# A change to a kernel

A Trainium2 kernel in Tile for eight cores. Each change is traced through the code before it is run; then its result is given, and at the end why.

## The inputs

From the reference program:

~~~python
D_MODEL = 1024
BATCH = 1
SEQ = 2048
DEPTH = 1
MEM_LEN = 256
CHUNK = 64
EPS = 1e-6
MLSTM_HEADS = 4
MLSTM_W = D_MODEL // 2
MLSTM_HD = MLSTM_W // MLSTM_HEADS
CONV_W = 4
F_BIAS_LO = 3.0
F_BIAS_HI = 6.0
GLA_HEADS = 4
GLA_WV = D_MODEL // 2
GLA_WK = GLA_WV // 2
GLA_DK = GLA_WK // GLA_HEADS
GLA_DV = GLA_WV // GLA_HEADS
GLA_RANK = 16
GLA_TAU = 16.0
XATTN_HEADS = 4
XATTN_HD = D_MODEL // XATTN_HEADS
D_FF = 4 * D_MODEL
IN_SPLITS = [MLSTM_W, MLSTM_W, MLSTM_W, MLSTM_W, MLSTM_HEADS, MLSTM_HEADS,
             GLA_WK, GLA_WK, GLA_WV, GLA_WV, GLA_RANK]
D_IN = sum(IN_SPLITS)
IN_SPLIT_IDX = [int(c) for c in np.cumsum(IN_SPLITS)[:-1]]
MIX_W = MLSTM_W + GLA_WV
kernel_name = 'hybrid_mlstm_gla_block'
_drawn_inputs = setup_float32
def setup_float32(seed: int = 0) -> dict:
    key = jax.random.key(0)
    ks = jax.random.split(key, 24)
    f32 = jnp.float32
    def nrm(k, shape, scale):
        return jax.random.normal(k, shape, f32) * scale
    def gain(k, shape):
        return 1.0 + 0.01 * jax.random.normal(k, shape, f32)
    f_bias = (jnp.linspace(F_BIAS_LO, F_BIAS_HI, MLSTM_HEADS, dtype=f32)[None]
              + nrm(ks[6], (DEPTH, MLSTM_HEADS), 0.01))
    return {
        'x': nrm(ks[0], (BATCH, SEQ, D_MODEL), 1.0),
        'mem': nrm(ks[1], (BATCH, MEM_LEN, D_MODEL), 1.0),
        'mix_norm_g': gain(ks[2], (DEPTH, D_MODEL)),
        'w_in': nrm(ks[3], (DEPTH, D_MODEL, D_IN), D_MODEL ** -0.5),
        'conv_w': nrm(ks[4], (DEPTH, CONV_W, 2 * MLSTM_W), CONV_W ** -0.5),
        'conv_b': nrm(ks[5], (DEPTH, 2 * MLSTM_W), 0.01),
        'mlstm_i_b': nrm(ks[7], (DEPTH, MLSTM_HEADS), 0.1),
        'mlstm_f_b': f_bias,
        'mlstm_norm_g': gain(ks[8], (DEPTH, MLSTM_W)),
        'gla_wa2': nrm(ks[9], (DEPTH, GLA_RANK, GLA_WK), GLA_RANK ** -0.5),
        'gla_ba': nrm(ks[10], (DEPTH, GLA_WK), 0.1),
        'gla_norm_g': gain(ks[11], (DEPTH, GLA_WV)),
        'w_out': nrm(ks[12], (DEPTH, MIX_W, D_MODEL), MIX_W ** -0.5),
        'xattn_norm_g': gain(ks[13], (DEPTH, D_MODEL)),
        'mem_norm_g': gain(ks[14], (DEPTH, D_MODEL)),
        'wq_x': nrm(ks[15], (DEPTH, D_MODEL, D_MODEL), D_MODEL ** -0.5),
        'wk_x': nrm(ks[16], (DEPTH, D_MODEL, D_MODEL), D_MODEL ** -0.5),
        'wv_x': nrm(ks[17], (DEPTH, D_MODEL, D_MODEL), D_MODEL ** -0.5),
        'wo_x': nrm(ks[18], (DEPTH, D_MODEL, D_MODEL), D_MODEL ** -0.5),
        'mlp_norm_g': gain(ks[19], (DEPTH, D_MODEL)),
        'w1': nrm(ks[20], (DEPTH, D_MODEL, D_FF), D_MODEL ** -0.5),
        'w2': nrm(ks[21], (DEPTH, D_FF, D_MODEL), D_FF ** -0.5),
        'final_norm_g': gain(ks[22], (D_MODEL,)),
    }
def setup_float32(seed=0):
    import zlib
    import numpy as np
    out = dict(_drawn_inputs(seed))
    spreads = {}
    factors = {'mix_norm_g': 5.368,
     'conv_b': 64.0,
     'mlstm_i_b': 64.0,
     'mlstm_norm_g': 200.0,
     'gla_ba': 3.067,
     'gla_norm_g': 35.018,
     'xattn_norm_g': 23.447,
     'mem_norm_g': 24.349,
     'mlp_norm_g': 177.225,
     'final_norm_g': 178.351}
    for name, (base, spread) in spreads.items():
        noise = np.random.default_rng([zlib.crc32(name.encode()), seed]).standard_normal(out[name].shape)
        drawn = base * np.exp(spread * noise) if base else spread * noise
        out[name] = __import__('jax').numpy.asarray(drawn.astype(out[name].dtype))
    for name, factor in factors.items():
        out[name] = (out[name] * factor).astype(out[name].dtype)
    return out
def setup_inputs():
    return {k: jnp.asarray(v).astype(jnp.bfloat16) for k, v in setup_float32(0).items()}
~~~

## The kernel

This version passes the check below. Parts that the changes do not touch are left out, as marked.

~~~python
import math
from concourse import mybir
import concourse.bass as bass
A = mybir.AluOpType
AF = mybir.ActivationFunctionType
AX = mybir.AxisListType
BF = mybir.dt.bfloat16
F32 = mybir.dt.float32
H16 = mybir.dt.float16
LN16 = math.log(16.0)
EPS = 1e-6
NEG = -1.0e30
LNC = math.log(0.25 * 128 ** -0.5)
PE = mybir.EngineType.PE
PL = mybir.EngineType.Pool
CORE = ("core_a", "core_b", "hbm")
def input_shard_spec():
    return {
        "wk_x": (None, None, CORE),
        "wv_x": (None, None, CORE),
    }
def kernel(tc, ins, outs):
    nc = tc.nc
    out = outs[0]
    G = [list(range(8))]
    ds = bass.ds
    x = ins["x"][0]
    mem = ins["mem"][0]
    w_in = ins["w_in"][0]
    nc.scalar.preload_act_table_set("natural_log_exp_and_others")
    pid = nc.partition_id()
    with tc.sbuf_pool(name="cst", bufs=1) as cst, \
            tc.sbuf_pool(name="wp", bufs=1) as wp, \
            tc.psum_pool(name="ps", bufs=1) as ps:
        def mm_bank(name):
            return ps.tile([128, 512], F32, name=name, tag="mm", bufs=4)
        def tp_bank(name):
            return ps.tile([128, 8, 128], H16, name=name, tag="tp", bufs=2)
        def sm_bank(name):
            return ps.tile([128, 512], F32, name=name, tag="sm", bufs=2)
        mx_cm = tc.sbuf_pool(name="mix", bufs=1)
        mx_ = mx_cm.__enter__()
        wk = mx_
        DV, AC = mybir.EngineType.DVE, mybir.EngineType.Activation
        ms0 = tc.manual_schedule(engines={PE, PL, DV, AC})
        ms0.__enter__()
        xt = cst.tile([128, 2, 1024], BF, name="xt")
        for t in range(2):
            nc.sync.dma_start(out=xt[:, t, :], in_=x[ds(pid * 256 + t * 128, 128), :])
        xh = mx_.tile([3, 1024], BF, name="xh", tag="wks")
        nc.sync.dma_start(out=xh[:], in_=x[ds((pid * 256 + 2045) % 2048, 3), :])
        ptab = cst.tile([128, 16], F32, name="ptab")
        nc.vector.memset(ptab[:, 0:8], 1.0)
        nc.vector.memset(ptab[:, 8:16], 0.0)
        half = cst.tile([128, 16], F32, name="half")
        nc.vector.memset(half[:], -0.5)
        epsc = cst.tile([128, 1], F32, name="epsc")
        nc.vector.memset(epsc[:], EPS)
        mask01 = mx_.tile([128, 384], H16, name="mask01")
        nc.vector.memset(mask01[:], 1.0)
        ident = cst.tile([128, 128], BF, name="ident")
        nc.gpsimd.memset(ident[:], 1.0)
        nc.gpsimd.affine_select(out=ident[:], in_=ident[:], pattern=[[-1, 128]], compare_op=A.is_equal, fill=0.0,
                                base=0, channel_multiplier=1)
        identh = cst.tile([128, 128], H16, name="identh")
        nc.vector.tensor_copy(identh[:], ident[:])
        identf = cst.tile([128, 128], F32, name="identf")
        nc.vector.tensor_copy(identf[:], ident[:])
        vec = cst.tile([50, 128], BF, name="vec")
        vec2 = cst.tile([32, 128], BF, name="vec2")
        voff = {}
        rows = [0, 0]
        def vload(which, key, ap, n):
            row = rows[which]
            nc.gpsimd.dma_start(out=(vec, vec2)[which][row:row + n, :], in_=ap)
            voff[key] = row + 50 * which
            rows[which] += n
        vload(0, "mixg", ins["mix_norm_g"].rearrange("o (k p) -> (o k) p", p=128), 8)
        vload(0, "ba", ins["gla_ba"].rearrange("o (k p) -> (o k) p", p=128), 2)
        vload(0, "cw", ins["conv_w"][0].rearrange("j (k p) -> (j k) p", p=128), 32)
        vload(0, "cb", ins["conv_b"].rearrange("o (k p) -> (o k) p", p=128), 8)
        W_ga = mx_.tile([128, 8, 16], BF, name="w_ga")
        nc.gpsimd.dma_start(out=W_ga[:], in_=w_in[:, 3592:3608].rearrange("(k p) c -> p k c", p=128))
        ifb = mx_.tile([4, 2], BF, name="ifb")
        nc.gpsimd.dma_start(out=ifb[:, 0:1], in_=ins["mlstm_i_b"].rearrange("o h -> h o"))
        nc.gpsimd.dma_start(out=ifb[:, 1:2], in_=ins["mlstm_f_b"].rearrange("o h -> h o"))
        wa2 = mx_.tile([16, 256], BF, name="wa2")
        nc.gpsimd.dma_start(out=wa2[:], in_=ins["gla_wa2"][0])
        for o in (0, 256):
            nc.gpsimd.affine_select(out=mask01[:, o:o + 128], in_=mask01[:, o:o + 128], pattern=[[1, 128]],
                                    compare_op=A.is_ge, fill=0.0, base=0, channel_multiplier=-1)
        vload(1, "memg", ins["mem_norm_g"].rearrange("o (k p) -> (o k) p", p=128), 8)
        vload(1, "mng", ins["mlstm_norm_g"].rearrange("o (k p) -> (o k) p", p=128), 4)
        vload(1, "gng", ins["gla_norm_g"].rearrange("o (k p) -> (o k) p", p=128), 4)
        vload(1, "xg", ins["xattn_norm_g"].rearrange("o (k p) -> (o k) p", p=128), 8)
        vload(1, "mlpg", ins["mlp_norm_g"].rearrange("o (k p) -> (o k) p", p=128), 8)
        LV = cst.tile([128, 8, 2, 256], H16, name="LV", tag="x1")
        nc.gpsimd.memset(LV[:, 0:6], 0.0)
        RING = 9
        def chunk(name, pieces, shape=None):
            t = wp.tile([128, 8, 512], BF, name=name, tag="ring", bufs=RING)
            v = t if shape is None else t[:].rearrange("p a b -> p (a b)")[:, 0:shape[0] * shape[1]].rearrange(
                "p (a b) -> p a b", a=shape[0])
            for (dst, src) in pieces:
                nc.sync.dma_start(out=v[:, dst[0]:dst[1], :], in_=src)
            return v
        def colchunk(name, w, c0, n, parts=4):
            step = 8 // parts
            return chunk(name, [((i * step, (i + 1) * step),
                                 w[i * step * 128:(i + 1) * step * 128, c0:c0 + n].rearrange("(k p) c -> p k c", p=128))
                                for i in range(parts)], shape=(8, n))
        W_b = colchunk("w_gq_if", w_in, 2048, 264)
        W_mv = colchunk("w_mv", w_in, 1024, 512)
        W_mk = colchunk("w_mk", w_in, 512, 512)
        W_gv = colchunk("w_gv", w_in, 2568, 512)
        W_gk = colchunk("w_gk", w_in, 2312, 256)
        W_mq = colchunk("w_mq", w_in, 0, 512)
        W_mo = colchunk("w_mo", w_in, 1536, 512)
        W_gr = colchunk("w_gr", w_in, 3080, 512)
        memkv = wp.tile([128, 8, 512], BF, name="memkv", tag="ring", bufs=RING)
        memkvf = memkv[:].rearrange("p a b -> p (a b)")
        memt = memkvf[:, 0:2048].rearrange("p (t d) -> p t d", t=2)
        wkv = memkvf[:, 2048:4096].rearrange("p (w k c) -> p w k c", w=2, k=8)
        nc.sync.dma_start(out=memt, in_=mem.rearrange("(t p) d -> p t d", p=128))
        nc.sync.dma_start(out=wkv[:, 0], in_=ins["wk_x"][0].rearrange("(k p) c -> p k c", p=128))
        nc.sync.dma_start(out=wkv[:, 1], in_=ins["wv_x"][0].rearrange("(k p) c -> p k c", p=128))
        fg = cst.tile([128, 1024], BF, name="fg")
        wu = mm_bank("wu")
        for i in range(40):
            nc.tensor.matmul(wu[:, 0:128], lhsT=ident[:], rhs=ident[:], start=True, stop=True)
        pm = cst.tile([128, 8], F32, name="pm")
        nc.vector.tensor_copy(pm[:], ptab[:, ds(8 - pid, 8)])
        ones4 = mx_.tile([4, 128], F32, name="ones4")
        nc.vector.memset(ones4[:], 1.0)
        onesg = mx_.tile([128, 256], F32, name="onesg")
        nc.vector.memset(onesg[:], 1.0)
        gW = mx_.tile([128, 8, 80], BF, name="gW")
        nc.vector.memset(gW[:], 0.0)
        Rt = mx_.tile([128, 256], F32, name="Rt")
        nc.vector.memset(Rt[:], 0.0)
        vA = mx_.tile([128, 2, 4, 129], H16, name="vA")
        nc.vector.memset(vA[:, :, :, 128:129], 1.0)
        Sb = mx_.tile([128, 2, 256], H16, name="Sb")
        nc.vector.memset(Sb[:], 0.0)
        vT = cst.tile([128, 84], F32, name="vT")
        vTb = cst.tile([128, 84], BF, name="vTb")
        def vecT(src, c0, n):
            vps = ps.tile([128, 8, 128], BF, name=f"vps{c0}", tag="tp", bufs=2)
            nc.tensor.transpose(vps[:, 0, 0:n], src[0:n, :], ident[0:n, 0:n])
            nc.vector.tensor_copy(vT[:, c0:c0 + n], vps[:, 0, 0:n])
            nc.vector.tensor_copy(vTb[:, c0:c0 + n], vT[:, c0:c0 + n])
        vecT(vec, 0, 50)
        def vcol(key, i=0):
            return vT[:, voff[key] + i:voff[key] + i + 1]
        def rstd_of(ss, n, scale, name, P=128):
            r = wk.tile([P, n], F32, name=name)
            nc.vector.tensor_scalar(out=r[:], in0=ss, scalar1=scale, scalar2=EPS, op0=A.mult, op1=A.add)
            nc.gpsimd.tensor_tensor(out=r[:], in0=r[:], in1=half[0:P, 0:n], op=A.pow)
            return r
        junk = cst.tile([128, 1024], H16, name="junk")
        def tr_evac(xs, dst, gkey, name, P=128, ks=range(8), nd=5, idt=None, dt=H16):
            tp = ps.tile([128, 8, 128], dt, name=name + "_tp", tag="tp", bufs=2)
            ks = list(ks)
            for k in ks:
                nc.tensor.transpose(tp[:, k, 0:P], xs[:, k * 128:(k + 1) * 128], (identh if idt is None else idt)[0:P, 0:P])
            g0 = voff[gkey]
            k0 = ks[0]
            if nd:
                nc.vector.tensor_tensor(out=dst[:, k0:k0 + nd], in0=tp[:, k0:k0 + nd, 0:P],
                                        in1=vTb[:, g0 + k0:g0 + k0 + nd].unsqueeze(2).to_broadcast([128, nd, P]),
                                        op=A.mult)
            for k in ks[nd:]:
                nc.scalar.activation(dst[:, k], tp[:, k, 0:P], AF.Copy, scale=vT[:, g0 + k:g0 + k + 1])
        def norm_xs(src, name, P=128, sq_dve=False, early=False):
            ss = wk.tile([P, 1], F32, name=name + "_ss")
            xs = wk.tile([P, 1024], H16, name=name + "_xs", tag="xs3" if P == 3 else "xs128", bufs=1 if P == 3 else 2)
            if sq_dve:
                nc.vector.scalar_tensor_tensor(out=xs[:], in0=src, scalar=1.0, in1=src, op0=A.mult, op1=A.mult,
                                               accum_out=ss[:])
            else:
                nc.scalar.activation(junk[0:P, :], src, AF.Square, accum_out=ss[:])
            if early:
                r = wk.tile([P, 1], F32, name=name + "_r")
                nc.scalar.activation(r[:], ss[:], AF.Ln, scale=1.0 / 1024, bias=epsc[0:P, :])
                nc.scalar.activation(r[:], r[:], AF.Exp, scale=-0.5)
            else:
                r = rstd_of(ss[:], 1, 1.0 / 1024, name + "_r", P)
            if P == 3:
                nc.vector.tensor_tensor(out=r[:], in0=r[:], in1=pm[0:3, 0:1], op=A.mult)
            nc.vector.tensor_scalar(out=xs[:], in0=src, scalar1=r[:, 0:1], scalar2=None, op0=A.mult)
            return xs
        hT = mx_.tile([128, 8, 260], H16, name="hT", tag="t4c")
        xss0 = [norm_xs(xt[:, t, :], f"xn{t}", sq_dve=(t == 1), early=True) for t in range(2)]
        xsh = norm_xs(xh[:], "xnh", P=3, early=True)
        for t in range(2):
            tr_evac(xss0[t], hT[:, :, 4 + t * 128:132 + t * 128], "mixg", f"xn{t}")
        tr_evac(xsh, hT[:, :, 1:4], "mixg", "xnh", P=3, nd=8)
        ifbf = mx_.tile([4, 2], F32, name="ifbf")
        nc.vector.tensor_copy(ifbf[:], ifb[:])
        nc.vector.tensor_copy(gW[:, :, 64:80], W_ga[:])
        nc.vector.tensor_copy(gW[:, :, 0:4], W_b[:, :, 0:4])
        nc.vector.tensor_copy(gW[:, :, 32:36], W_b[:, :, 4:8])
        ms0.__exit__(None, None, None)
        EXK = cst.tile([128, 8, 512], H16, name="EXK")
        EXS = mx_.tile([128, 8, 772], H16, name="EXS")
        EXA = mx_.tile([128, 8, 10], F32, name="EXA")
        with tc.collective(replica_groups=G, shared_outs=[EXK[:], EXS[:], EXA[:]], sems=3) as cc:
            semS, semK, semA = cc.sems
            ms = tc.manual_schedule(engines={PE, PL})
            ms.__enter__()
            def conv_proj(W, h, ci, dst, name):
# ... lines 212 to 215 left out
                y = wk.tile([128, 256], F32, name=name + "_y", tag="cy", bufs=2)
# ... lines 217 to 220 left out
                th = wk.tile([128, 256], F32, name=name + "_th", tag="cth", bufs=2)
                ta = nc.scalar.activation(th[:], y[:], AF.Tanh, scale=0.5)
                return ta, nc.vector.scalar_tensor_tensor(out=dst, in0=th[:], scalar=1.0, in1=y[:], op0=A.add, op1=A.mult)
            def pair_proj(W, c0, dst, scale, name):
                u = mm_bank(name + "_u")
                for c in range(2):
                    for k in range(8):
                        nc.tensor.matmul(u[:, c * 256:(c + 1) * 256], lhsT=W[:, k, c0 + c * 128:c0 + (c + 1) * 128],
                                         rhs=hT[:, k, 4:260], start=(k == 0), stop=(k == 7))
                nc.scalar.activation(dst[:].rearrange("p c t -> p (c t)"), u[:], AF.Copy, scale=scale)
            def tok_proj(W, t, name, evac):
                u = mm_bank(name)
                for k in range(8):
                    nc.tensor.matmul(u[:], lhsT=hT[:, k, 4 + t * 128:132 + t * 128], rhs=W[:, k, :], start=(k == 0),
                                     stop=(k == 7))
                evac(u)
            kT = mx_.tile([128, 4, 256], H16, name="kT")
            qT = mx_.tile([128, 4, 256], H16, name="qT")
            gkT = mx_.tile([128, 2, 256], H16, name="gkT")
            gqT = mx_.tile([128, 2, 256], H16, name="gqT")
            gv = mx_.tile([128, 2, 512], H16, name="gv")
            vecT(vec2, 50, 32)
            def mv(t):
                tok_proj(W_mv, t, f"mv{t}", lambda u: nc.scalar.copy(
                    vA[:, t, :, 0:128], u[:].rearrange("p (h e) -> p h e", h=4)))
            def gvp(t):
                tok_proj(W_gv, t, f"gv{t}", lambda u: nc.scalar.copy(gv[:, t, :], u[:]))
            def kproj(h):
                return conv_proj(W_mk, h, 4 + h, kT[:, h, :], f"k{h}")
# ... lines 250 to 252 left out
            gaT = mx_.tile([16, 256], H16, name="gaT")
            nc.scalar.copy(gaT[:], gps[64:80, 0:256])
            irow = mx_.tile([4, 256], F32, name="irow")
            nc.vector.tensor_scalar(out=irow[:], in0=gps[0:4, 0:256], scalar1=ifbf[:, 0:1], scalar2=None, op0=A.add)
            zrow = mx_.tile([4, 256], F32, name="zrow")
# ... lines 258 to 263 left out
            def log_sigmoid(z, shape, name):
                az = wk.tile(shape, F32, name=name + "_a", **({"tag": "garg", "bufs": 2} if shape[0] == 128 else {}))
                nc.scalar.activation(az[:], z, AF.Abs)
                nc.scalar.activation(az[:], az[:], AF.Exp, scale=-1.0)
                nc.scalar.activation(az[:], az[:], AF.Ln, bias=1.0)
                ls = az
                nc.vector.scalar_tensor_tensor(out=ls[:], in0=z, scalar=0.0, in1=az[:], op0=A.min, op1=A.subtract)
                return ls
            lf = log_sigmoid(zrow[:], [4, 256], "lf")
            zg = wk.tile([128, 512], F32, name="zg", tag="garg", bufs=2)
# ... lines 274 to 277 left out
            Frow = mx_.tile([4, 256], F32, name="Frow")
            nc.vector.tensor_tensor_scan(out=Frow[:], data0=onesg[0:4, :], data1=lf[:], initial=0.0, op0=A.mult, op1=A.add)
            nc.vector.tensor_tensor(out=Rt[0:4, :], in0=irow[:], in1=Frow[:], op=A.subtract)
            Arow = mx_.tile([4, 256], F32, name="Arow")
            nc.vector.tensor_tensor_scan(out=Arow[:], data0=Rt[0:4, :], data1=Rt[0:4, :], initial=NEG, op0=A.max,
                                         op1=A.max)
            nAr = mx_.tile([4, 256], F32, name="nAr")
            nc.vector.tensor_scalar(out=nAr[:], in0=Arow[:], scalar1=-1.0, scalar2=None, op0=A.mult)
            NB = mx_.tile([128, 4, 256], F32, name="NB", tag="NB")
            NB2 = mx_.tile([128, 4, 128], F32, name="NB2")
            nAd = nc.dram_tensor("nAd", [1, 4, 256], F32)
# ... lines 289 to 291 left out
            Bc = mx_.tile([128, 2, 256], F32, name="Bc")
# ... lines 293 to 299 left out
            fadiag = mx_.tile([4, 8], F32, name="fadiag")
# ... lines 301 to 306 left out
            mine = mx_.tile([128, 772], H16, name="mine")
            minef = mx_.tile([128, 10], F32, name="minef")
            nc.vector.tensor_copy(minef[:, 0:8], cps[:, 256:264])
            cols = mx_.tile([128, 2, 96], F32, name="cols")
# ... lines 311 to 314 left out
            wcol = mx_.tile([128, 2, 4], F32, name="wcol")
# ... lines 316 to 319 left out
            nc.vector.tensor_copy(minef[:, 8:10], Bc[:, :, 255])
            incA = cc.remote_dma_broadcast_einops(EXA[:], minef[:], remote_sem=semA, repeat="R p f -> S p R f")
            gvp(1)
            kproj(2)
# ... lines 324 to 326 left out
            for half_ in (128, 64, 32):
                n = 128 // half_
                Bv = Bc[:].rearrange("p c (n two s) -> p (c n) two s", two=2, s=half_)
                arg = wk.tile([128, 2 * n, 2, half_], F32, name=f"ga{half_}", tag="garg", bufs=2)
# ... lines 331 to 333 left out
                E = wk.tile([128, 2 * n, 2, half_], H16, name=f"gE{half_}", tag=f"gE{half_}")
# ... lines 335 to 337 left out
            argd = wk.tile([128, 16, 32], F32, name="gad", tag="garg", bufs=2)
# ... lines 339 to 343 left out
            bl16 = mx_.tile([128, 2], F32, name="bl16")
            nc.vector.tensor_scalar(out=bl16[:], in0=minef[:, 8:10], scalar1=1.0 / 16, scalar2=None, op0=A.mult)
            kwT = wk.tile([128, 2, 256], H16, name="kwT")
# ... lines 347 to 349 left out
            kw = wk.tile([128, 2, 2, 128], H16, name="kw", tag="xs3")
# ... lines 351 to 355 left out
            wks = mx_.tile([128, 2, 4, 128], H16, name="wks", tag="wks")
# ... lines 357 to 375 left out
            for hp in range(2):
# ... lines 377 to 384 left out
                else:
                    st_last = nc.vector.tensor_copy(mine[:, hp * 258:(hp + 1) * 258], st[:, 0:258])
            incS = cc.remote_dma_broadcast_einops(EXS[:], mine[:], remote_sem=semS, repeat="R p f -> S p R f")
            for (dst, src) in ((NB2[:], NB[:, :, 128:256]), (NB[:, :, 0:128], NB[:, :, 0:128])):
                nc.gpsimd.affine_select(out=dst, in_=src, pattern=[[0, 4], [1, 128]], compare_op=A.is_ge, fill=NEG,
                                        base=0, channel_multiplier=-1)
            with tc.issue_after(st_act.ins):
                mxs = [norm_xs(memt[:, t, :], f"mn{t}") for t in range(2)]
            cc.wait_inc(semA, incA, acquire=[EXA[:]])
            with tc.issue_after(st_last.ins):
                sc = EXA
                dec = mx_.tile([128, 8, 6], F32, name="dec")
# ... lines 397 to 399 left out
                Gs = mx_.tile([128, 9, 6], F32, name="Gs")
# ... lines 401 to 403 left out
                L = mx_.tile([128, 8, 4], F32, name="L")
                nc.vector.tensor_tensor(out=L[:], in0=sc[:, :, 0:4], in1=sc[:, :, 4:8], op=A.add)
                nc.vector.tensor_tensor(out=L[:], in0=L[:], in1=Gs[:, 1:9, 0:4], op=A.add)
                pneg = mx_.tile([128, 8], F32, name="pneg")
                nc.vector.tensor_scalar(out=pneg[:], in0=pm[:], scalar1=-1.0, scalar2=-NEG, op0=A.add, op1=A.mult)
                nc.vector.tensor_tensor(out=L[:], in0=L[:], in1=pneg[:].unsqueeze(2).to_broadcast([128, 8, 4]), op=A.add)
                m_in = mx_.tile([128, 4], F32, name="m_in")
                nc.vector.reduce_max(out=m_in[:], in_=L[:].rearrange("p j h -> p h j"), axis=AX.X)
                nc.vector.tensor_tensor(out=m_in[:], in0=m_in[:], in1=Gs[:, 0, 0:4], op=A.max)
                wj = mx_.tile([128, 8, 6], F32, name="wj")
# ... lines 414 to 419 left out
            ab = mx_.tile([128, 2, 3, 4], F32, name="ab")
            Ap = mx_.tile([128, 2, 4], F32, name="Ap")
# ... lines 422 to 432 left out
            dg = mx_.tile([128, 7, 6, 128], H16, name="dg")
# ... lines 434 to 444 left out
            with tc.issue_after(eafter.ins):
                for h in range(4):
                    E = wk.tile([128, 384], H16, name=f"E{h}", tag="E", bufs=4)
# ... lines 448 to 450 left out
            tmo = mx_.tile([128, 2, 512], H16, name="tmo")
            ggr = mx_.tile([128, 2, 512], H16, name="ggr")
            def mo_evac(t, u):
                nc.scalar.activation(tmo[:, t, :], u[:], AF.Tanh, scale=0.5)
                nc.vector.tensor_scalar(out=tmo[:, t, :], in0=tmo[:, t, :], scalar1=1.0, scalar2=None, op0=A.add)
            def mo(t):
                tok_proj(W_mo, t, f"mo{t}", lambda u: mo_evac(t, u))
            def gr_evac(t, u):
                th = wk.tile([128, 512], H16, name="grth", tag="grth", bufs=2)
                nc.scalar.activation(th[:], u[:], AF.Tanh, scale=0.5)
                nc.vector.scalar_tensor_tensor(out=ggr[:, t, :], in0=th[:], scalar=1.0, in1=u[:], op0=A.add, op1=A.mult)
            Ps = []
            def scoresT(h):
                sT = mm_bank(f"sT{h}")
                nc.tensor.matmul(sT[:, 0:256], lhsT=kT[:, h, 0:128], rhs=qT[:, h, 0:256], start=True, stop=True)
                nc.tensor.matmul(sT[:, 256:384], lhsT=kT[:, h, 128:256], rhs=qT[:, h, 128:256], start=True, stop=True)
                P = Es[h]
                nc.vector.scalar_tensor_tensor(out=P[:], in0=sT[:, 0:384], scalar=math.exp(LNC), in1=Es[h][:],
                                               op0=A.mult, op1=A.mult)
                Ps.append(P)
# ... lines 471 to 476 left out
            numl = mx_.tile([128, 2, 4, 129], F32, name="numl")
            for h in range(4):
                P = Ps[h]
# ... lines 480 to 487 left out
            for half_ in (128, 64, 32):
                E = gargs[half_]
# ... lines 490 to 498 left out
            Eq = wk.tile([128, 16, 32], BF, name="Eq", tag="gE128")
            nc.scalar.activation(Eq[:], argd[:], AF.Exp, scale=1.0 / 16)
            Ek = wk.tile([128, 16, 32], BF, name="Ek", tag="gE64")
# ... lines 502 to 508 left out
            E0_ = wk.tile([128, 2, 256], H16, name="E0_", tag="gE32")
            nc.scalar.activation(E0_[:], Bc[:], AF.Exp, scale=1.0 / 16)
            q0 = mx_.tile([128, 2, 256], H16, name="q0")
            nc.vector.scalar_tensor_tensor(out=q0[:], in0=E0_[:], scalar=16.0, in1=gqT[:], op0=A.mult, op1=A.mult)
            def hs(tile_, h, a, b):
                p0 = (h % 2) * 64
                return tile_[p0:p0 + 64, h // 2, a:b]
            kw_ = dict(skip_group_check=True)
            PG = mx_.tile([128, 4, 384], H16, name="PG")
            for h in range(4):
                AT = mm_bank(f"AT{h}")
# ... lines 520 to 539 left out
            mT = mx_.tile([128, 8, 256], H16, name="mT", tag="t4a")
            for t in range(2):
                tr_evac(mxs[t], mT[:, :, t * 128:(t + 1) * 128], "memg", f"mn{t}", nd=4)
            mo(1)
            cc.wait_inc(semS, incS, acquire=[EXS[:]])
            Cb = mx_.tile([128, 4, 129], H16, name="Cb")
            cb0 = sm_bank("cb0")
# ... lines 547 to 557 left out
            x1 = cst.tile([128, 2, 1024], F32, name="x1", tag="x1")
            gm0 = voff["mng"]
            gmf = cst.tile([128, 8], F32, name="gmf")
            nc.vector.tensor_scalar(out=gmf[:], in0=vT[:, gm0:gm0 + 8], scalar1=0.5, scalar2=None, op0=A.mult)
            gmh = cst.tile([128, 8], BF, name="gmh")
            nc.vector.tensor_scalar(out=gmh[:], in0=vT[:, gm0:gm0 + 8], scalar1=0.5, scalar2=None, op0=A.mult)
            ys = []
            nums = wk.tile([128, 2, 4, 129], F32, name="nums", tag="NB")
            def ymix(t):
                y = wk.tile([128, 1024], H16, name=f"y{t}", tag="xs128", bufs=2)
# ... lines 568 to 588 left out
                ss = wk.tile([128, 8], F32, name=f"hss{t}")
# ... lines 590 to 594 left out
                rs = wk.tile([128, 8], F32, name=f"hr{t}")
# ... lines 596 to 598 left out
                rd = wk.tile([128, 4], F32, name=f"rd{t}")
# ... lines 600 to 606 left out
                for h in range(4):
                    nc.vector.scalar_tensor_tensor(out=y[:, 512 + h * 128:640 + h * 128],
                                                   in0=og[:, h * 128:(h + 1) * 128], scalar=rs[:, 4 + h:5 + h],
                                                   in1=ggr[:, t, h * 128:(h + 1) * 128], op0=A.mult, op1=A.mult)
                for h in range(4):
                    nc.vector.scalar_tensor_tensor(out=y[:, h * 128:(h + 1) * 128], in0=num[:, h, 0:128],
                                                   scalar=rs[:, h:h + 1], in1=tmo[:, t, h * 128:(h + 1) * 128],
                                                   op0=A.mult, op1=A.mult)
            ymix(0)
            minek = cst.tile([128, 512], H16, name="minek")
            kvp = mm_bank("kvp")
            for k in range(8):
                nc.tensor.matmul(kvp[:, 0:256], lhsT=wkv[:, 0, k, :], rhs=mT[:, k, :], start=(k == 0), stop=(k == 7))
            for t in range(2):
                for k in range(8):
                    nc.tensor.matmul(kvp[:, 256 + t * 128:384 + t * 128], lhsT=mT[:, k, t * 128:(t + 1) * 128],
                                     rhs=wkv[:, 1, k, :], start=(k == 0), stop=(k == 7))
            nc.scalar.copy(minek[:], kvp[:])
            incK = cc.remote_dma_broadcast_einops(EXK[:], minek[:], remote_sem=semK, repeat="R p f -> S p R f")
            tok_proj(W_gr, 1, "gr1", lambda u: gr_evac(1, u))
            ymix(1)
            W_o = [colchunk(f"w_out{i}", ins["w_out"][0], i * 512, 512) for i in range(2)]
            W_q = [colchunk(f"w_q{i}", ins["wq_x"][0], i * 512, 512) for i in range(2)]
            W_xo = [colchunk(f"w_xo{i}", ins["wo_x"][0], i * 512, 512) for i in range(2)]
            W_1 = [colchunk(f"w1_{i}", ins["w1"][0], i * 512, 512) for i in range(8)]
            yT = mx_.tile([128, 2, 8, 128], H16, name="yT", tag="t4a")
            def y_tr(t):
                tp = tp_bank(f"yt{t}")
                for k in (4, 5, 6, 7, 0, 1, 2, 3):
                    nc.tensor.transpose(tp[:, k, :], ys[t][:, k * 128:(k + 1) * 128], identh[:])
                for k in (4, 5, 6):
                    nc.scalar.activation(yT[:, t, k], tp[:, k], AF.Copy, scale=gmf[:, k:k + 1])
                nc.vector.tensor_tensor(out=yT[:, t, 7:8], in0=tp[:, 7:8],
                                        in1=gmh[:, 7:8].unsqueeze(2).to_broadcast([128, 1, 128]), op=A.mult)
                nc.vector.tensor_tensor(out=yT[:, t, 0:4], in0=tp[:, 0:4],
                                        in1=gmh[:, 0:4].unsqueeze(2).to_broadcast([128, 4, 128]), op=A.mult)
            xT = cst.tile([128, 2, 8, 128], H16, name="xT")
            def wout(t):
                sp = wk.tile([128, 2], F32, name=f"x1ss{t}")
                for i in range(2):
                    o = mm_bank(f"wo{t}{i}")
                    for k in (4, 5, 6, 7, 0, 1, 2, 3):
                        nc.tensor.matmul(o[:], lhsT=yT[:, t, k, :], rhs=W_o[i][:, k, :], start=(k == 4), stop=(k == 3))
                    xv = x1[:, t, i * 512:(i + 1) * 512]
                    nc.vector.tensor_tensor(out=xv, in0=o[:], in1=xt[:, t, i * 512:(i + 1) * 512], op=A.add)
                    nc.scalar.activation(junk[:, 0:512], xv, AF.Square, accum_out=sp[:, i:i + 1])
                return rms2(sp, f"x1r{t}")
            def rms2(sp, name):
                r = wk.tile([128, 1], F32, name=name)
                nc.vector.tensor_scalar(out=r[:], in0=sp[:, 0:1], scalar1=1.0 / 1024, scalar2=EPS, op0=A.mult, op1=A.add)
                nc.vector.scalar_tensor_tensor(out=r[:], in0=sp[:, 1:2], scalar=1.0 / 1024, in1=r[:], op0=A.mult,
                                               op1=A.add)
                nc.gpsimd.tensor_tensor(out=r[:], in0=r[:], in1=half[:, 0:1], op=A.pow)
                return r
            xss = {}
            def x1_scale(t, r):
                xs = wk.tile([128, 1024], H16, name=f"x1s{t}", tag="xs128", bufs=2)
                nc.vector.tensor_scalar(out=xs[:], in0=x1[:, t, :], scalar1=r[:, 0:1], scalar2=None, op0=A.mult)
                xss[t] = xs
            y_tr(0)
            x1_scale(0, wout(0))
            y_tr(1)
            x1_scale(1, wout(1))
            for t in range(2):
                tr_evac(xss[t], xT[:, t], "xg", f"x1n{t}")
            cc.wait_inc(semK, incK, acquire=[EXK[:]])
        ms.__exit__(None, None, None)
        mx_cm.__exit__(None, None, None)
        late_cm = tc.sbuf_pool(name="late", bufs=1, reuse_waits="tile")
        late = late_cm.__enter__()
        wk = late
        ms = tc.manual_schedule(engines={PE})
        ms.__enter__()
        qx = late.tile([128, 2, 8, 128], H16, name="qx")
        aT = late.tile([128, 2, 8, 128], H16, name="aT")
        x2 = x1
        x2T = late.tile([128, 2, 8, 128], BF, name="x2T")
        hT1 = late.tile([128, 32, 2, 128], BF, name="hT1")
        sm = wk.tile([128, 2, 4], F32, name="smx")
        mx = wk.tile([128, 2, 4], F32, name="mx")
        Pms = [wk.tile([128, 4, 256], H16, name=f"Pm{t}") for t in range(2)]
        def wq(t, i):
            q_ = mm_bank(f"xq{t}{i}")
            for c in range(4):
                for k in range(8):
                    nc.tensor.matmul(q_[:, c * 128:(c + 1) * 128], lhsT=W_q[i][:, k, c * 128:(c + 1) * 128],
                                     rhs=xT[:, t, k, :], start=(k == 0), stop=(k == 7))
            nc.scalar.copy(qx[:, t, i * 4:(i + 1) * 4, :].rearrange("p c t -> p (c t)"), q_[:])
        def scores(t, i):
            s_ = mm_bank(f"sc{t}{i}")
            for h2 in range(2):
                h = i * 2 + h2
                for c in range(2):
                    nc.tensor.matmul(s_[:, h2 * 256:(h2 + 1) * 256], lhsT=qx[:, t, 2 * h + c, :],
                                     rhs=EXK[:, 2 * h + c, 0:256], start=(c == 0), stop=(c == 1))
            m_ = mx[:, t, i * 2:i * 2 + 2]
            nc.vector.reduce_max(out=m_, in_=s_[:].rearrange("p (h m) -> p h m", h=2), axis=AX.X)
            nc.vector.tensor_scalar(out=m_, in0=m_, scalar1=-1.0 / 16, scalar2=None, op0=A.mult)
            for h2 in range(2):
                h = i * 2 + h2
                nc.scalar.activation(Pms[t][:, h, :], s_[:, h2 * 256:(h2 + 1) * 256], AF.Exp, bias=mx[:, t, h:h + 1],
                                     scale=1.0 / 16, accum_out=sm[:, t, h:h + 1])
            nc.vector.reciprocal(sm[:, t, i * 2:i * 2 + 2], sm[:, t, i * 2:i * 2 + 2])
            for h2 in range(2):
                h = i * 2 + h2
                nc.vector.tensor_scalar(out=Pms[t][:, h, :], in0=Pms[t][:, h, :], scalar1=sm[:, t, h:h + 1],
                                        scalar2=None, op0=A.mult)
        def attend(t):
            tp = tp_bank(f"pt{t}")
            PT = wk.tile([128, 8, 128], H16, name=f"PT{t}", tag="PT", bufs=2)
            for h in range(4):
                for m in range(2):
                    nc.tensor.transpose(tp[:, h * 2 + m, :], Pms[t][:, h, m * 128:(m + 1) * 128], identh[:])
                if h == 1:
                    nc.vector.tensor_copy(PT[:, 0:4], tp[:, 0:4])
            nc.scalar.copy(PT[:, 4:8], tp[:, 4:8])
            for i in range(2):
                a_ = mm_bank(f"av{t}{i}")
                for c in range(4):
                    d = i * 4 + c
                    h = d // 2
                    for m in range(2):
                        nc.tensor.matmul(a_[:, c * 128:(c + 1) * 128],
                                         lhsT=EXK[:, d, 256 + m * 128:384 + m * 128], rhs=PT[:, h * 2 + m, :],
                                         start=(m == 0), stop=(m == 1))
                (nc.scalar.copy if i == 0 else nc.vector.tensor_copy)(
                    aT[:, t, i * 4:(i + 1) * 4, :].rearrange("p c t -> p (c t)"), a_[:])
        r2 = {}
        def xo(t):
            sp = wk.tile([128, 2], F32, name=f"x2ss{t}")
            xb = wk.tile([128, 1024], BF, name=f"x2b{t}")
            for i in range(2):
                o = mm_bank(f"xo{t}{i}")
                for k in range(8):
                    nc.tensor.matmul(o[:], lhsT=aT[:, t, k, :], rhs=W_xo[i][:, k, :], start=(k == 0), stop=(k == 7))
                xv = x2[:, t, i * 512:(i + 1) * 512]
                nc.vector.tensor_tensor(out=xv, in0=o[:], in1=xv, op=A.add)
                nc.scalar.copy(xb[:, i * 512:(i + 1) * 512], xv)
            for i in range(2):
                nc.scalar.activation(junk[:, 0:512], x2[:, t, i * 512:(i + 1) * 512], AF.Square,
                                     accum_out=sp[:, i:i + 1])
            r = wk.tile([128, 1], F32, name=f"x2r{t}")
            nc.vector.tensor_scalar(out=r[:], in0=sp[:, 0:1], scalar1=1.0 / 1024, scalar2=EPS, op0=A.mult, op1=A.add)
            nc.vector.scalar_tensor_tensor(out=r[:], in0=sp[:, 1:2], scalar=1.0 / 1024, in1=r[:], op0=A.mult, op1=A.add)
            nc.vector.reciprocal(r[:], r[:])
            r2[t] = r
            return xb
        def x2tr(t, xb):
            for i in range(2):
                tr_evac(xb, x2T[:, t], "mlpg", f"x2n{t}{i}", ks=range(i * 4, i * 4 + 4), nd=3 - i, idt=ident, dt=BF)
        def w1(t):
            for i in range(8):
                h_ = mm_bank(f"h1_{t}{i}")
                for c in range(4):
                    for k in range(8):
                        nc.tensor.matmul(h_[:, c * 128:(c + 1) * 128], lhsT=W_1[i][:, k, c * 128:(c + 1) * 128],
                                         rhs=x2T[:, t, k, :], start=(k == 0), stop=(k == 7))
                r_ = wk.tile([128, 512], BF, name="relu", tag="relu", bufs=3)
                nc.scalar.activation(r_[:], h_[:], AF.Relu)
                nc.vector.tensor_tensor(out=hT1[:, i * 4:(i + 1) * 4, t, :],
                                        in0=r_[:].rearrange("p (c t) -> p c t", c=4),
                                        in1=r_[:].rearrange("p (c t) -> p c t", c=4), op=A.mult)
        wq(0, 0)
        wq(0, 1)
        wq(1, 0)
        scores(0, 0)
        scores(0, 1)
        wq(1, 1)
        scores(1, 0)
        attend(0)
        scores(1, 1)
        xb0 = xo(0)
        attend(1)
        x2tr(0, xb0)
        xb1 = xo(1)
        W_2 = [chunk(f"w2_{i}", [((j, j + 1), ins["w2"][0][i * 512 + j * 128:i * 512 + (j + 1) * 128, :].rearrange(
            "(k p) c -> p k c", p=128)) for j in range(4)], shape=(4, 1024)) for i in range(8)]
        w1(0)
        x2tr(1, xb1)
        w1(1)
        OUTS = [wp.tile([128, 8, 512], BF, name=f"OUT{i}", tag="ring", bufs=RING) for i in range(4)]
        with tc.collective(replica_groups=G, shared_outs=[o_[:] for o_ in OUTS], sems=4) as cc:
            for t in range(2):
                sp = wk.tile([128, 2], F32, name=f"fss{t}")
                for i in range(2):
                    ob = mm_bank(f"o2_{t}{i}")
                    for c in range(32):
                        nc.tensor.matmul(ob[:], lhsT=hT1[:, c, t, :], rhs=W_2[c // 4][:, c % 4, i * 512:(i + 1) * 512],
                                         start=(c == 0), stop=(c == 31))
                    xv = x2[:, t, i * 512:(i + 1) * 512]
                    nc.vector.scalar_tensor_tensor(out=xv, in0=ob[:], scalar=r2[t][:, 0:1], in1=xv, op0=A.mult, op1=A.add)
                    nc.scalar.activation(junk[:, 0:512], xv, AF.Square, accum_out=sp[:, i:i + 1])
                r = rms2(sp, f"fr{t}")
                fo = wk.tile([128, 1024], BF, name=f"fo{t}")
                for i in range(2):
                    sl = slice(i * 512, (i + 1) * 512)
                    nc.vector.scalar_tensor_tensor(out=fo[:, sl], in0=x2[:, t, sl], scalar=r[:, 0:1], in1=fg[:, sl],
                                                   op0=A.mult, op1=A.mult)
                    O_ = OUTS[t * 2 + i]
                    sem = cc.sems[t * 2 + i]
                    inc = cc.remote_dma_broadcast_einops(O_[:], fo[:, sl], remote_sem=sem, repeat="R p f -> S p R f")
                    cc.wait_inc(sem, inc, acquire=[O_[:]])
                    nc.sync.dma_start(
                        out=out[0].rearrange("(r t p) d -> t p r d", t=2, p=128)[t, :, :, sl], in_=O_[:])
        ms.__exit__(None, None, None)
        late_cm.__exit__(None, None, None)
~~~

## The check

Each version is built for the chip and then run in the instruction-level simulator with its race detector on. The run must end, and the outputs must be finite and agree with the reference within bounds. A version can fail by a data race, a semaphore race, a deadlock, NaN or inf, wrong values, a read of memory that it has not written, or a refusal by the build. The simulator fills memory that was never written with NaN and refuses most reads of bytes that still belong to an earlier tile. Tile gives a tile its slot at its first write; tiles of one tag take their slots in the order in which the code first writes them, while other ready work may be reordered; a deadlock over slots is found when the kernel is built.

## Change 1, to the kernel above

~~~diff
--- before.py
+++ after.py
@@ -1,6 +1,9 @@
 import math
 from concourse import mybir
 import concourse.bass as bass
+from concourse.libnrt import PhysicalAddress
+from concourse.replica_groups import logical_to_physical_core_id
+from concourse.kernels.custom_comms.operand import get_peer_info
 A = mybir.AluOpType
 AF = mybir.ActivationFunctionType
 AX = mybir.AxisListType
@@ -804,9 +807,16 @@
                                                    op0=A.mult, op1=A.mult)
                     O_ = OUTS[t * 2 + i]
                     sem = cc.sems[t * 2 + i]
-                    inc = cc.remote_dma_broadcast_einops(O_[:], fo[:, sl], remote_sem=sem, repeat="R p f -> S p R f")
-                    cc.wait_inc(sem, inc, acquire=[O_[:]])
-                    nc.sync.dma_start(
-                        out=out[0].rearrange("(r t p) d -> t p r d", t=2, p=128)[t, :, :, sl], in_=O_[:])
+                    for arm in tc.SwitchCoreId([PL, mybir.EngineType.SP], n=128):
+                        rank = arm.logical % 8
+                        base = arm.logical - rank
+                        peers = [PhysicalAddress.from_phys(logical_to_physical_core_id(base + q), node_id=arm.pa.node_id) for q in range(8)]
+                        to0 = [get_peer_info(p_, peers[0]) for p_ in peers]
+                        cc.remote_dma(O_[:, rank, :], fo[:, sl], remote_sem=sem, pid=to0[rank].peer_pid,
+                                      routing_id=to0[rank].peer_routing_id, dma_engine_mask=to0[rank].peer_dma_mask)
+                        if rank == 0:
+                            cc.wait_inc(sem, sum(bin(p_.peer_dma_mask).count("1") for p_ in to0), acquire=[O_[:]])
+                            nc.sync.dma_start(
+                                out=out[0].rearrange("(r t p) d -> t p r d", t=2, p=128)[t, :, :, sl], in_=O_[:])
         ms.__exit__(None, None, None)
         late_cm.__exit__(None, None, None)
~~~

### Trace

1. The diff, in order.
 - Hunk 1 adds three imports: `PhysicalAddress`, `logical_to_physical_core_id`, `get_peer_info`. It touches no memory.
 - Hunk 2 removes one broadcast, one `cc.wait_inc` and one output DMA per `(t, i)`. It puts a `tc.SwitchCoreId([PL, SP], n=128)` in their place.
 - Each arm does a single `cc.remote_dma` from `fo[:, sl]` to `O_[:, rank, :]` with `remote_sem=sem`.
 - The wait and the DMA from `O_` to `out` now stand under `if rank == 0:`.
 - Buffers touched: `fo`, `OUTS[0..3]` (tag `ring`) and DRAM `out`. Semaphores touched: `cc.sems[0..3]`. No PSUM bank, pool tag or tile shape changes.

2. Names. `PL` is defined at the top as `mybir.EngineType.Pool`, and `mybir` is imported. `G` is one group of eight, and `rank = arm.logical % 8` runs 0..7. `base` is 0 for logical 0..7 and 120 for logical 127. `peers` has eight entries and `to0` has eight entries, so `to0[rank]` is in range. `p_` is a loop name used in the `to0` comprehension and again in the sum, and nothing else reads it. The existence of the imported functions cannot be settled from printed lines; their names and arguments are used consistently.

3. Shapes. `O_` is `[128, 8, 512]` BF, so `O_[:, rank, :]` is `[128, 512]`. `fo[:, sl]` is `[128, 512]` BF out of `[128, 1024]`. Each side moves 1024 bytes per partition with the same dtype. At rank 0 the destination covers elements 0..511, at rank 3 elements 1536..2047, and at rank 7 elements 3584..4095 of 4096. The eight writers fill `O_` on core 0 exactly, with no overlap. The old pattern `"R p f -> S p R f"` placed sender R at slot R too, so the position within `O_` is kept.

4. Operands and engines. The Trainium skill's DMA page says DMA cannot reach PSUM; both ends here are SBUF. The same page allows plain DMAs from SP and from GpSimd. The switch names Pool and SP, and the only DMA to `out` is on `nc.sync`. No compute operand is added. Closed.

5. Is `fo[:, sl]` complete before it is sent? Its writer is `nc.vector.scalar_tensor_tensor(out=fo[:, sl], ...)` immediately above the switch. The send reads that same slice, and Tile tracks that read after write. For `(t, i) = (0, 0)` the slice is 0:512, and for (0, 1) it is 512:1024, which is disjoint. For t=1, `fo1` is a separate tile by default tag. `late` has `bufs=1`, but names differ, so no slot is shared. Closed by `name=f"fo{t}"`.

6. Do the semaphore counts agree? The waiter asks for `sum(bin(p_.peer_dma_mask).count("1") for p_ in to0)`. Each sender q uses `dma_engine_mask=to0[q].peer_dma_mask`, so if every engine of its mask posts one increment, sender q adds exactly its popcount. If each mask had two bits, the wait would be 16; if four bits, 32. The sum is over the same eight records that the senders index, the self-send at rank 0 included. An early partial sum cannot meet it, because the total of all eight is demanded.
 - Each `(t, i)` has its own `cc.sems[t * 2 + i]`: 0, 1, 2, 3. No later send can fill an earlier wait, so the shared-semaphore hazard on the DMA page does not arise.
 - That one engine posts one increment is the builder's doing. The two lines are at least consistent with each other.

7. Could a core hang? Cores 1..7 send and have no `cc.wait_inc`. Core 0 waits on eight sends, and every arm, rank 0's too, issues `cc.remote_dma` ahead of `if rank == 0:`. At `(0, 0)` core 0 sends first and then waits. Other cores need nothing back from core 0's output wait. At `(1, 1)` the same holds. The printed lines form no cycle.

8. Ring slots. `OUTS[0..3]` take the four ring slots after the eight `W_2` chunks, with `RING = 9`. On core 0 remote writers must not land while that slot's previous tile is still read. `shared_outs=[o_[:] for o_ in OUTS]` is unchanged and declares these buffers to the collective, whose ready signals guard its peers' writes. On cores 1..7 no writer targets `OUTS` at all, so there is less traffic. No conflict is shown.

9. Reading `O_` on core 0: `cc.wait_inc(..., acquire=[O_[:]])` precedes the output DMA in the same arm. The acquire covers all eight slots, and step 3 has all eight written. No stale SBUF byte is read by that DMA.

10. Who writes `out`? In the old code the sequence broadcast, wait, DMA ran on every core. `t, :, :, sl` with r=8, p=128 moves 8 × 128 rows by 512 columns, and four trips give 2048 × 1024. So each core wrote its whole `out`.
 - After the change, the arm with logical 0 has rank 0 and executes all four DMAs. Its `out` is complete.
 - The arm with logical 3 has rank 3: it sends `fo[:, sl]` to `O_[:, 3, :]` on core 0, skips the branch and ends. The arm with logical 7 does likewise.
 - Does any other line write `out` on cores 1..7? The printed code uses `outs[0]` as `out`, and the only store to it is the one now under `if rank == 0:`. The left-out lines lie before the final collective, where the final result does not exist yet.

11. Is `out` one tensor shared by all cores? `input_shard_spec` lists only `wk_x` and `wv_x`, and no output spec is printed. Every core formerly stored all rows `r = 0..7` to the same indices of its `out`, after an all-to-all broadcast whose only purpose was to give every core all rows. If `out` were one shared tensor, eight cores would have been storing to the same bytes with nothing ordering them. The passing code therefore points to a separate `out` per core.

12. On that reading the outputs of cores 1..7 are never written. The simulator fills unwritten memory with NaN, so seven of eight outputs hold NaN over all 2048 × 1024 elements. No engine reads them, so the fault appears in the output comparison and not as a refused read. The one escape is a check that compares only core 0's tensor, and the printed lines do not exclude that.

13. Weighing. The sends, slots, counts and waits close on the printed lines. Builder limits on a switch inside a collective remain unseen and get little weight. The one fault that holds on every schedule is the missing store on ranks 1..7, met when outputs are compared. The forecast is NaN in the outputs of the cores other than 0, with a real chance of a pass if only core 0 is examined.

Verdict before the run: it produces NaN or inf (chance of passing: 40 in 100).

### Result

The version passed the check.

## Why change 1 passed

A near version read memory that it had not written, or went out of bounds:

~~~text
concourse.bass_interp.WorkerFailure: Worker process crashed during simulation: 2 (exit code 1), 3 (exit code 1), 5 (exit code 1), 6 (exit code 1), 7 (exit code 1), 8 (exit code 1)
Worker 2 raised RuntimeError: Attempt to read data for sbuf tensor OUT0_2300 (id: 210) accessed memory that's potentially conflicting with
- w1_7_1211 (line 104, id: 161)
(The other workers' errors are in this exception's `raised`, and on stderr.)
~~~

From that version to this one:

~~~diff
--- before.py
+++ after.py
@@ -808,5 +808,5 @@
                     O_ = OUTS[t * 2 + i]
                     sem = cc.sems[t * 2 + i]
-                    for arm in tc.SwitchCoreId([PL], n=128):
+                    for arm in tc.SwitchCoreId([PL, mybir.EngineType.SP], n=128):
                         rank = arm.logical % 8
                         base = arm.logical - rank
@@ -817,6 +817,6 @@
                         if rank == 0:
                             cc.wait_inc(sem, sum(bin(p_.peer_dma_mask).count("1") for p_ in to0), acquire=[O_[:]])
-                    nc.sync.dma_start(
-                        out=out[0].rearrange("(r t p) d -> t p r d", t=2, p=128)[t, :, :, sl], in_=O_[:])
+                            nc.sync.dma_start(
+                                out=out[0].rearrange("(r t p) d -> t p r d", t=2, p=128)[t, :, :, sl], in_=O_[:])
         ms.__exit__(None, None, None)
         late_cm.__exit__(None, None, None)
~~~

Reads of `O_` are the place where it could most easily have broken. Every arm pushes `fo[:, sl]` to `peers[0]`, so only core 0 receives rows; on cores 1 to 7 nothing writes `OUTS`.

In the near version the `nc.sync.dma_start` stood after the switch, on every core. The message says `OUT0` was read where bytes may still belong to `w1_7`. The ring order fits: `OUT0` is the 32nd `ring` tile and `W_1[7]` the 23rd, nine apart with `RING = 9`.

Here the store stands under `if rank == 0:`, and `mybir.EngineType.SP` joins the switch because that DMA issues on `nc.sync`. Cores 1 to 7 never read `O_`.

On core 0 the eight pushes fill `O_[:, 0..7, :]`. `cc.wait_inc` blocks nothing by itself; it announces the count, and `acquire=[O_[:]]` makes the store, a dependent in the same arm, wait for it. Each `(t, i)` has its own semaphore.

The deciding rule, from the message and the check: the simulator refuses most reads of a tile whose bytes the core has neither written nor received. The pass also shows that leaving `out` unwritten by cores 1 to 7 does not fail this check; likely only core 0's is compared.

On a chip. No chip run of this version is shown, and a pass in the simulator leaves that open.

The trace in hindsight. Step 12 went wrong: "so the fault appears in the output comparison". That each core's `out` is compared was assumed, and no printed line says so. Step 12 itself named the escape, yet step 13 ranked it second. The code gave a hint: the whole rewrite gathers to `peers[0]` and lets rank 0 alone store all 2048 × 1024 elements, a sensible design only if one complete copy counts.

Step 8 is false in its count: eight `W_2` chunks and four `OUTS` make twelve tiles, and `RING = 9` leaves one slot. `OUT1` to `OUT3` must reuse `W_2` slots, so their sends likely wait on `W_2` releases.

Step 7 treats core 0 as halting at `wait_inc`; it only declares a count, and the store carries the wait. Steps 9 and 10 did reach the real protection: the store follows `acquire` inside the arm, and the other cores read nothing.

To carry over. When a broadcast becomes a gather to one core, check that every read of the receive buffer moves into that core's arm, with its engine in the switch. Settle which core's output is compared before counting unwritten copies as a fault.
